# A change to a kernel

A Trainium2 kernel in Tile. Each change is traced through the code before it is run; then its result is given, and at the end why.

## The inputs

From the reference program:

~~~python
D_MODEL = 1024
BATCH = 1
SEQ = 1024
DEPTH = 2
CHUNK = 64
N_MIXERS = 2
N_S5_LAYERS = (DEPTH + 1) // 2
N_SGU_LAYERS = DEPTH // 2
BRANCH = D_MODEL
S5_GROUP = 16
S5_GROUPS = BRANCH // S5_GROUP
S5_STATE = 64
SGU_BLOCK = 128
SGU_HEADS = 8
SGU_HEAD_DIM = BRANCH // SGU_HEADS
RMS_EPS = 1e-6
LN_EPS = 1e-5
DT_MIN = 1e-3
DT_MAX = 1e-1
RE_CLIP = -1e-4
kernel_name = "hybrid_s5_gmlp_streaming_trunk"
_first_inputs = setup_inputs
_narrow_inputs = setup_inputs
~~~

## The kernel

This version passes the check below. Parts that the changes do not touch are left out, as marked.

~~~python
import math
from contextlib import ExitStack
import numpy as np
import concourse.bass as bass
import concourse.tile as tile
from concourse import mybir
from concourse.masks import make_identity
from concourse._compat import with_exitstack
F32 = mybir.dt.float32
F32R = mybir.dt.float32r
I32 = mybir.dt.int32
AF = mybir.ActivationFunctionType
ALU = mybir.AluOpType
PSUM = bass.MemoryType.PSUM
DRAM = bass.MemoryType.DRAM
P = 128
D = 1024
KT = D // P
G = 64
HG = 16
NS = 64
L = 8
NC = D // L
NH = NC - 1 + HG
HALF = 512
MAGIC = 12582912.0
START = 4
RATE = (25, 20)
LAG = {"tab": -1, "gen": 0, "pe": 1, "cs": 1, "in": 3, "state": 5, "toep": 6, "out": 8, "toep2": 2, "out2": 0}
DIRECT = 7
EARLY = 3
EC = 2
MMB = 4
PREP = 0
MINB = {"wn": 2, "b0": 2, "wt": 2, "cs": 2, "us": 2, "hh": 2}
RMS_EPS = 1e-6
LN_EPS = 1e-5
RE_CLIP = -1e-4
def split_const(value, bits, parts):
    out = []
    rest = value
    for _ in range(parts - 1):
        e = math.floor(math.log2(abs(rest)))
        q = 2.0 ** (e - bits + 1)
        c = math.floor(rest / q) * q
        out.append(c)
        rest -= c
    out.append(float(np.float32(rest)))
    return out
@with_exitstack
def trunk(ctx, tc, x, norm_g, final_g, s5_w_in, A_re, A_im, log_dt, B_re, B_im, C_re, C_im,
          s5_D, w_glu, b_glu, s5_w_out, sgu_w_in, ln_g, ln_b, w_s, b_s, sgu_w_out, out):
    nc = tc.nc
    V, S, GP, T, Q = nc.vector, nc.scalar, nc.gpsimd, nc.tensor, nc.sync
    x2 = x[0]
    o2 = out[0]
    const = ctx.enter_context(tc.tile_pool(name="const", bufs=1))
    wsp = ctx.enter_context(tc.tile_pool(name="ws", bufs=2))
    stp = ctx.enter_context(tc.tile_pool(name="st", bufs=2))
    smp = ctx.enter_context(tc.tile_pool(name="small", bufs=2))
    psp = ctx.enter_context(tc.tile_pool(name="ps", bufs=1, space=PSUM))
    drp = ctx.enter_context(tc.tile_pool(name="dr", bufs=1, space=DRAM))
    ident = const.tile([P, P], F32, name="ident")
    make_identity(nc, ident)
    def mmps():
        return psp.tile([P, HALF], F32, name="mm", tag="mm", bufs=MMB)
    aux_n = [0]
    def auxps():
        aux_n[0] += 1
        return psp.tile([P, HALF], F32, name="aux", tag="aux", bufs=8 - MMB)
    rawp = []
    raw_n = [0]
    def raw_tile(shape):
        raw_n[0] += 1
        return rawp[raw_n[0] % len(rawp)].tile(shape, F32, name="raw", tag="raw")
    def mm3(ps, a, b, first, last):
        (ah, al), (bh, bl) = a, b
        T.matmul(ps, lhsT=ah, rhs=bh, start=first, stop=False)
        T.matmul(ps, lhsT=ah, rhs=bl, start=False, stop=False)
        T.matmul(ps, lhsT=al, rhs=bh, start=False, stop=last)
    def sub_hi(eng, lo, src, hi):
        eng.tensor_tensor(lo, src, hi.bitcast(F32), ALU.subtract)
    def rsqrt(v, w=1):
        y, t, q = (smp.tile([P, w], F32, name=f"rs_{c}{w}") for c in "ytq")
        def square_by_v():
            if w == 1:
                V.scalar_tensor_tensor(t, y, y[:, 0:1], v, ALU.mult, ALU.mult)
            else:
                V.tensor_tensor(t, y, y, ALU.mult)
                V.tensor_tensor(t, t, v, ALU.mult)
        V.tensor_scalar(y.bitcast(I32), v.bitcast(I32), -0.5, 1597463007.0, ALU.mult, ALU.add)
        square_by_v()
        V.scalar_tensor_tensor(y, t, -3.0, y, ALU.add, ALU.mult)
        square_by_v()
        V.tensor_scalar(q, t, -0.01171875, 0.15625, ALU.mult, ALU.add)
        V.tensor_tensor(q, q, t, ALU.mult)
        V.scalar_tensor_tensor(y, q, -0.9375, y, ALU.add, ALU.mult)
        return y
    def load_w(src, col0, lo_eng=None, raw=None):
        if raw is None:
            raw = raw_tile([P, KT, P])
        Q.dma_start(raw, src[:, col0:col0 + P].rearrange("(k p) c -> p k c", p=P))
        hi = wsp.tile([P, KT, P], F32R, name="w_hi", tag="hi")
        lo = wsp.tile([P, KT, P], F32R, name="w_lo", tag="lo")
        S.activation(hi, raw, AF.Copy)
        sub_hi(lo_eng or V, lo, raw, hi)
        return hi, lo
    def project(ps, w, a, half):
        hi, lo = w
        mh, ml = a
        cs = slice(half * HALF, (half + 1) * HALF)
        for k in range(KT):
            mm3(ps, (hi[:, k], lo[:, k]), (mh(k)[:, cs], ml(k)[:, cs]), k == 0, k == KT - 1)
    def load_panel(src, col0, hi, lo, c0, lo_eng=None):
        for kc in range(KT // 2):
            raw = raw_tile([P, 2, HALF])
            Q.dma_start(raw, src[2 * kc * P:2 * (kc + 1) * P, col0:col0 + HALF].rearrange("(k p) c -> p k c", p=P))
            for i in range(2):
                h = hi(2 * kc + i)[:, c0:c0 + HALF]
                S.activation(h, raw[:, i], AF.Copy)
                sub_hi(lo_eng or V, lo(2 * kc + i)[:, c0:c0 + HALF], raw[:, i], h)
    def apply_panel(ps, a, n, hi, lo, c0):
        ahi, alo = a
        ns = slice(n * P, (n + 1) * P)
        for k in range(KT):
            mm3(ps, (ahi(k, ns), alo(k, ns)), (hi(k)[:, c0:c0 + HALF], lo(k)[:, c0:c0 + HALF]), k == 0, k == KT - 1)
    def cmul(eng, orr, oi, ar, ai, br, bi, t):
        eng.tensor_tensor(orr, ar, br, ALU.mult)
        eng.tensor_tensor(t, ai, bi, ALU.mult)
        eng.tensor_tensor(orr, orr, t, ALU.subtract)
        eng.tensor_tensor(oi, ar, bi, ALU.mult)
        eng.tensor_tensor(t, ai, br, ALU.mult)
        eng.tensor_tensor(oi, oi, t, ALU.add)
    A = ctx.enter_context(tc.tile_pool(name="A", bufs=1))
    ahi = A.tile([P, KT, D], F32R, name="ahi")
    alo = A.tile([P, KT, D], F32R, name="alo")
    def a_hi(k):
        return ahi[:, k]
    def a_lo(k):
        return alo[:, k]
    a_ops = (a_hi, a_lo)
    g0 = const.tile([P, KT], F32, name="g0")
    bglu = const.tile([P, KT], F32, name="bglu")
    rawp.append(ctx.enter_context(tc.tile_pool(name="raw1", bufs=1, side="right")))
    held_cm = tc.tile_pool(name="held", bufs=1)
    held = held_cm.__enter__()
    per_cm = tc.tile_pool(name="per", bufs=1, side="right")
    per = per_cm.__enter__()
    tmp_cm = tc.tile_pool(name="ptmp", bufs=1, side="right")
    ptmp = tmp_cm.__enter__()
    xp_cm = tc.tile_pool(name="xp", bufs=1, side="right")
    xp = xp_cm.__enter__()
    xh = [xp.tile([P, 4, D], F32, name=f"xh{h}") for h in range(2)]
    dr = [xp.tile([P, 4, P], F32, name=f"dr{h}") for h in range(2)]
    def load_x(half, b0, b1, c0, c1):
        Q.dma_start(xh[half][:, b0:b1, c0:c1],
                    x2[half * HALF + b0 * P:half * HALF + b1 * P, c0:c1].rearrange("(b p) c -> p b c", p=P))
    def x_norm(half):
        junk = xp.tile([P, D], F32, name="junk")
        ss, v = xp.tile([P, 4], F32, name=f"ss{half}"), xp.tile([P, 4], F32, name=f"v{half}")
        for b in range(4):
            S.activation(junk, xh[half][:, b], AF.Square, accum_out=ss[:, b:b + 1])
        V.tensor_scalar(v, ss, 1.0 / D, RMS_EPS, ALU.mult, ALU.add)
        r = rsqrt(v, 4)
        for b in range(4):
            V.tensor_scalar(dr[half][:, b], ident, r[:, b:b + 1], None, ALU.mult)
    def x_tiles(half, ks):
        for k in ks:
            ps = mmps() if half == 0 and 4 <= k < 7 else auxps()
            for b in range(4):
                T.matmul(ps[:, b * P:(b + 1) * P], lhsT=xh[half][:, b, k * P:(k + 1) * P], rhs=dr[half][:, b],
                         start=True, stop=True)
            hv = ahi[:, k, half * HALF:(half + 1) * HALF]
            S.activation(hv, ps, AF.Copy, scale=g0[:, k:k + 1])
            V.scalar_tensor_tensor(alo[:, k, half * HALF:(half + 1) * HALF], ps, g0[:, k:k + 1], hv.bitcast(F32),
                                   ALU.mult, ALU.subtract)
    n_tmp = [0]
    def tmp(shape=(P, G), dt=F32):
        n_tmp[0] += 1
        return ptmp.tile(list(shape), dt, name=f"t{n_tmp[0]}")
    anat = tmp((G, 4, NS))
    ldt = tmp()
    bn = tmp((P, G, HG))
    bs = tmp((P, G, HG))
    cnat = xp.tile([P, KT, 3, NS], F32, name="cnat")
    dskip = held.tile([P, KT], F32, name="dskip")
    kpad = [held.tile([P, (2 * L - 1) * HG], F32, name=f"kpad{i}") for i in range(2)]
    eyej = held.tile([P, HG], F32, name="eyej")
    def load_params():
        for r in range(2):
            Q.dma_start(anat[:, r], A_re[0])
            Q.dma_start(anat[:, 2 + r], A_im[0])
        Q.dma_start(ldt, log_dt[0].partition_broadcast(P))
        Q.dma_start(bn[0:NS], B_re[0].rearrange("g p h -> p g h"))
        Q.dma_start(bn[NS:P], B_im[0].rearrange("g p h -> p g h"))
        for i, src in enumerate((C_re, C_im, C_re)):
            Q.dma_start(cnat[:, :, i], src[0].rearrange("g h p -> (g h) p").rearrange("(t r) p -> r t p", r=P))
        Q.dma_start(bs[0:NS], bn[NS:P])
        Q.dma_start(bs[NS:P], bn[0:NS])
        Q.dma_start(dskip, s5_D[0].rearrange("(b p) -> p b", p=P))
    ar, ai = tmp(), tmp()
    def a_params():
        ps = auxps()
        T.transpose(ps[:, 0:G], anat[:, 0:2].rearrange("p a b -> p (a b)"), ident[0:G, 0:G])
        T.transpose(ps[:, G:2 * G], anat[:, 2:4].rearrange("p a b -> p (a b)"), ident[0:G, 0:G])
        V.tensor_scalar(ar, ps[:, 0:G], RE_CLIP, None, ALU.min)
        V.tensor_copy(ai, ps[:, G:2 * G])
    def s5_params():
        ts, stt, tt = V.tensor_scalar, V.scalar_tensor_tensor, V.tensor_tensor
# ... lines 210 to 249 left out
        ea = held.tile([P, 2, G], F32, name="ea")
# ... lines 251 to 254 left out
        tv = th[:, 0:G].rearrange("p (b u g) -> p b u g", u=2, g=4)
# ... lines 256 to 260 left out
        n, nh, nl, r = tmp(sh2), tmp(sh2), tmp(sh2), tmp(sh2)
# ... lines 262 to 301 left out
        eb = per.tile([P, 2, 32, 17], F32, name="eb")
        ea16 = per.tile([P, 2, 32, 8], F32, name="ea16")
        te = xp.tile([P, 32, 8], F32, name="te")
        for e, size, lo in ((eb, 17, G), (ea16, 8, G + 32)):
# ... lines 306 to 310 left out
            while k < size - 1:
# ... lines 312 to 316 left out
                k += w
        for kp in kpad:
            GP.memset(kp[:, 0:(L - 1) * HG], 0.0)
        tt(eyej, ident[:, 0:HG], ident[:, HG:2 * HG], ALU.add)
        for i in range(2, P // HG):
            tt(eyej, eyej, ident[:, i * HG:(i + 1) * HG], ALU.add)
        lp = tmp((P, 2, G, L))
        mu = tmp((P, 2, G, L))
        t1, tb = tmp(), tmp((P, G, 4))
        GP.memset(lp[:, 0, :, 0], 1.0)
        GP.memset(lp[:, 1, :, 0], 0.0)
# ... lines 328 to 330 left out
        den, nr, br, bi = tmp(), tmp(), tmp(), tmp()
# ... lines 332 to 363 left out
        b0, b1 = tmp((P, G, HG)), tmp((P, G, HG))
        shb = [P, G, HG]
        GP.tensor_tensor(b0, br.unsqueeze(2).broadcast_to(shb), bn, ALU.mult)
        GP.tensor_tensor(b1, bi.unsqueeze(2).broadcast_to(shb), bs, ALU.mult)
        GP.tensor_tensor(b0, b0, b1, ALU.add)
        Q.dma_start(b_d.rearrange("b p x -> p b x"), b0.rearrange("p (b g) h -> p b (g h)", g=8))
        return dict(dt=dskip, ea=ea, eb=eb, ea16=ea16)
    sg_d = [drp.tile([P, D], F32, name=f"sg_d{i}") for i in range(8)]
    p_d = [drp.tile([P, D], F32, name=f"p_d{i}") for i in range(8)]
    x1_d = [drp.tile([P, D], F32, name=f"x1_d{i}") for i in range(8)]
    u_d = [drp.tile([8, HG, L, NC], F32, name=f"u_d{i}") for i in range(8)]
    y_d = [drp.tile([8, HG, L, NC], F32, name=f"y_d{i}") for i in range(8)]
    t_d = [drp.tile([8, HG, L, P], F32, name=f"t_d{i}") for i in range(8)]
    g_d = drp.tile([KT, P, 6 * P], F32, name="g_d")
    b_d = drp.tile([KT, P, P], F32, name="b_d")
    in_w, in_st = {}, {}
    def in_mm(i, half):
        ps = mmps()
        project(ps, in_w[i], a_ops, half)
        return ps
    def in_out(i, half, ps):
        if half == 0:
            in_st[i] = stp.tile([P, D], F32, name="stage", tag="st")
        st = in_st[i]
        hs = slice(half * HALF, (half + 1) * HALF)
        if i < 8:
            V.tensor_copy(st.rearrange("p (m c) -> p m c", m=L)[:, ::-1, half * 64:(half + 1) * 64],
                          ps.rearrange("p (c m) -> p m c", m=L))
        else:
            S.activation(st[:, hs], ps, AF.Silu)
        if half == 1:
            if i < 8:
                S.dma_start(u_d[i].rearrange("g j m c -> (g j) (m c)"), st)
            else:
                S.dma_start(sg_d[i - 8], st)
    def in_half(i, half):
        in_out(i, half, in_mm(i, half))
    warm = smp.tile([P, 1], F32, name="warm")
    GP.memset(warm, 0.0)
    S.activation(warm, warm, AF.Square)
    for b in range(4):
        load_x(0, b, b + 1, 0, D)
    Q.dma_start(g0, norm_g[0].rearrange("(k p) -> p k", p=P))
    in_w[0] = load_w(s5_w_in[0], 0)
    load_x(1, 0, 2, 0, D)
    load_x(1, 2, 4, 0, D)
    in_w[1] = load_w(s5_w_in[0], P, raw=xp.tile([P, KT, P], F32, name="raw_x"))
    load_params()
    Q.dma_start(bglu, b_glu[0].rearrange("(k p) -> p k", p=P))
    x_norm(0)
    x_tiles(0, range(KT))
    p00 = in_mm(0, 0)
    x_norm(1)
    a_params()
    in_out(0, 0, p00)
    in_half(1, 0)
    x_tiles(1, range(KT))
    p01 = in_mm(0, 1)
    in_out(0, 1, p01)
    in_w[2] = load_w(s5_w_in[0], 2 * P, GP)
    in_half(1, 1)
    prm = s5_params()
    xp_cm.__exit__(None, None, None)
    tmp_cm.__exit__(None, None, None)
    wk_cm = tc.tile_pool(name="wk", bufs=1, reuse_waits="tile")
    wk = wk_cm.__enter__()
    gen_cm = tc.tile_pool(name="gen", bufs=1, side="right", reuse_waits="tile")
    wg = gen_cm.__enter__()
    UG = 4
    U4 = [P, UG, NC]
    tabs, wns, wts, xns, b0s, css, ksb, tts, us, ysb, hhs, gps = ({} for _ in range(12))
    def gen_tab(b):
        e = wg.tile([P, 2, UG, 8, 16], F32, name="e", bufs=nb["e"])
        sh = [P, UG, 8, 16]
        b_r, b_i = (prm["eb"][:, i, b * UG:(b + 1) * UG, 0:16].unsqueeze(2).broadcast_to(sh) for i in range(2))
        a_r, a_i = (prm["ea16"][:, i, b * UG:(b + 1) * UG].unsqueeze(3).broadcast_to(sh) for i in range(2))
        t = wg.tile(sh, F32, name="et")
        cmul(GP, e[:, 0], e[:, 1], a_r, a_i, b_r, b_i, t)
        tabs[b] = e.rearrange("p r g a b -> p r g (a b)")
    def load_g(b):
        gps[b] = wg.tile([P, 6 * P], F32, name="gp", bufs=nb["gp"])
        Q.dma_start(gps[b], g_d[b])
        b0s[b] = wk.tile([P, 8, HG], F32, name="b0", bufs=nb["b0"])
        Q.dma_start(b0s[b].rearrange("p g h -> p (g h)"), b_d[b])
    def gen(u):
        os_ = slice((u % 2) * UG, (u % 2) * UG + UG)
        sh = [P, UG, HG, L]
        tmpv = wg.tile(sh, F32, name="gtmp")
        g = gps[u // 2]
        ca, cb, bn, bs = (g[:, i * P:(i + 1) * P].rearrange("p (g h) -> p g h", h=HG)[:, os_] for i in range(4))
        lp, mu = ([g[:, i * P + r * 64:i * P + (r + 1) * 64].rearrange("p (g l) -> p g l", l=L)[:, os_] for r in range(2)]
                  for i in (4, 5))
        def outer(dst, pw, first, second):
            V.tensor_tensor(dst, pw[0].unsqueeze(2).broadcast_to(sh), first.unsqueeze(3).broadcast_to(sh), ALU.mult)
            V.tensor_tensor(tmpv, pw[1].unsqueeze(2).broadcast_to(sh), second.unsqueeze(3).broadcast_to(sh), ALU.mult)
            V.tensor_tensor(dst, dst, tmpv, ALU.add)
        wns[u] = wg.tile(sh, F32, name="wn", bufs=nb["wn"])
        outer(wns[u], mu, bn, bs)
        xns[u] = wk.tile(sh, F32, name="xn", bufs=nb["xn"])
        outer(xns[u], lp, ca, cb)
    def gen_pe(u):
        wn = wns[u]
        ps = auxps()
        for i in range(UG):
            T.transpose(ps[:, i * P:(i + 1) * P], wn[:, i].rearrange("p j m -> p (j m)"), ident)
        wt = wk.tile([P, UG, P], F32, name="wt", bufs=nb["wt"])
        S.activation(wt.rearrange("p g c -> p (g c)"), ps, AF.Copy)
        wts[u] = wt
        if u // 2 >= DIRECT:
            b, o = u // 2, (u % 2) * UG
            ps = auxps()
            for i in range(UG):
                T.matmul(ps[:, i * HG:(i + 1) * HG], lhsT=xns[u][:, i].rearrange("p h d -> p (h d)"), rhs=b0s[b][:, o + i],
                         start=True, stop=True)
            if o == 0:
                ksb[b] = wk.tile([P, 8, HG], F32, name="ksb", bufs=nb["ksb"])
            S.activation(ksb[b][:, o:o + UG].rearrange("p g j -> p (g j)"), ps[:, 0:UG * HG], AF.Copy)
    def load_cs(u):
        b = u // 2
        r0 = (u % 2) * NS
        cs_ = css[u] = wk.tile([P, 2, UG, NC], F32, name="cs", bufs=nb["cs"])
        for r in range(2):
            Q.dma_start(cs_[r * NS:(r + 1) * NS], tabs[b][r0:r0 + NS])
    def gen_toep(b):
        kp = kpad[b % 2]
        ps = auxps()
        T.transpose(ps[:, 0:P], ksb[b].rearrange("p g j -> p (g j)"), ident)
        kv = kp[:, (L - 1) * HG:]
        S.activation(kv.rearrange("p (d h) -> p h d", h=HG), ps[:, 0:P].rearrange("p (h d) -> p h d", d=L), AF.Copy)
        V.scalar_tensor_tensor(kv[:, 0:HG], eyej, prm["dt"][:, b:b + 1], kv[:, 0:HG], ALU.mult, ALU.add)
        Q.dma_start(t_d[b].rearrange("g j m x -> (g j) m x"),
                    bass.AP(kp.tensor, kp.offset, [kp.ap[0], (HG, L), (1, P)]))
        traw = wk.tile([P, 8, P], F32, name="traw", bufs=1)
        Q.dma_start(traw, t_d[b].rearrange("g j m x -> (j m) g x"))
        tts[b] = wk.tile([P, 8, HG, L], F32, name="toep", bufs=nb["toep"])
        for q in range(2):
            S.activation(tts[b][:, q * UG:(q + 1) * UG],
                         traw[:, q * UG:(q + 1) * UG].rearrange("p g (l h) -> p g h l", h=HG), AF.Copy)
    def ssm_in(u):
        b, o = u // 2, (u % 2) * UG
        us[u] = wk.tile(U4, F32, name="us", bufs=nb["us"])
        Q.dma_start(us[u], u_d[b][o:o + UG].rearrange("g j m c -> (j m) g c"))
        wt, uu = wts[u], us[u]
        co, si = css[u][:, 0], css[u][:, 1]
        ps = auxps()
        for i in range(UG):
            T.matmul(ps[:, i * P:(i + 1) * P], lhsT=wt[:, i], rhs=uu[:, i], start=True, stop=True)
        s0 = wk.tile(U4, F32, name="s0", bufs=2)
        s1 = wk.tile(U4, F32, name="s1", bufs=2)
        pv = ps.rearrange("p (g c) -> p g c", g=UG)
        S.activation(s1[0:NS], pv[NS:P], AF.Copy)
        S.activation(s1[NS:P], pv[0:NS], AF.Copy, scale=-1.0)
        S.activation(s0, pv, AF.Copy)
        GP.tensor_tensor(s1, s1, si, ALU.mult)
        GP.tensor_tensor(s0, s0, co, ALU.mult)
        V.tensor_tensor(s0, s0, s1, ALU.add)
        gg = s0
        for i in range(UG):
            g = u * UG + i
            V.tensor_tensor_scan(gg[:, i], prm["ea"][:, 1, g:g + 1].to_broadcast([P, NC]), s0[:, i], 0.0,
                                 ALU.mult, ALU.add)
        gw = s1
        S.activation(gw[0:NS], gg[NS:P], AF.Copy, scale=-1.0)
        S.activation(gw[NS:P], gg[0:NS], AF.Copy)
        hh = hhs[u] = wk.tile([P, UG, NH], F32, name="hh", bufs=nb["hh"])
        if b < DIRECT:
            S.activation(hh[:, :, NC - 1:NH], b0s[b][:, o:o + UG], AF.Copy)
        hv = hh[:, :, 0:NC - 1]
        GP.tensor_tensor(hv, gg[:, :, 0:NC - 1], co[:, :, 0:NC - 1], ALU.mult)
        V.tensor_tensor(gw, gw, si, ALU.mult)
        V.tensor_tensor(hv, hv, gw[:, :, 0:NC - 1], ALU.add)
    def state_out(u):
        b, o = u // 2, (u % 2) * UG
        xn, hh = xns[u], hhs[u]
        ysb[u] = wk.tile(U4, F32, name="ysb", bufs=nb["ysb"])
        merged = b < DIRECT
        if merged and o == 0:
            ksb[b] = wk.tile([P, 8, HG], F32, name="ksb", bufs=nb["ksb"])
        nh = NH if merged else NC - 1
        GP.memset(ysb[u][:, :, 0:1], 0.0)
        for q in range(2):
            ps = auxps()
            for i in range(2):
                T.matmul(ps[:, i * nh:(i + 1) * nh], lhsT=xn[:, 2 * q + i].rearrange("p h d -> p (h d)"), rhs=hh[:, 2 * q + i, 0:nh],
                         start=True, stop=True)
            pv = ps[:, 0:2 * nh].rearrange("p (g c) -> p g c", c=nh)
            if merged:
                S.activation(ksb[b][:, o + 2 * q:o + 2 * q + 2], pv[:, :, NC - 1:NH], AF.Copy)
            S.activation(ysb[u][:, 2 * q:2 * q + 2, 1:NC], pv[:, :, 0:NC - 1], AF.Copy)
    def ssm_out(u):
        b, o = u // 2, (u % 2) * UG
        tt_, uu, yy = tts[b], us[u], ysb[u].rearrange("p g c -> p (g c)")
        ps = auxps()
        for i in range(UG):
            T.matmul(ps[:, i * P:(i + 1) * P], lhsT=tt_[:, o + i].rearrange("p h l -> p (h l)"), rhs=uu[:, i], start=True, stop=True)
        V.tensor_tensor(yy, ps, yy, ALU.add)
        S.dma_start(y_d[b][o:o + UG].rearrange("g h l c -> (h l) g c"), ysb[u])
    todo = []
    for i in range(2, 16):
        todo.append((2 * i, 0, "w", i + 1))
        for half in range(2):
            todo.append((2 * i + half, 3, "half", (i, half)))
    for u in range(16):
        t0 = START + u * RATE[0] // RATE[1]
        tb = START + (u - u % 2) * RATE[0] // RATE[1]
        todo.append((t0 + LAG["gen"], 6, "gen", u))
        todo.append((t0 + LAG["pe"], 5, "pe", u))
        todo.append((t0 + LAG["cs"], 5.5, "cs", u))
        todo.append((t0 + LAG["in"], 1, "in", u))
        todo.append((t0 + LAG["state"], 4, "state", u))
        to = max(t0 + LAG["state"], START + (u | 1) * RATE[0] // RATE[1] + LAG["toep2"] + 1) + LAG["out2"]
        todo.append((START + (u | 1) * RATE[0] // RATE[1] + LAG["out"] if u // 2 < DIRECT else to, 4.5, "out", u))
        if u % 2 == 0:
            todo.append((t0 + LAG["tab"], 7, "tab", u // 2))
            todo.append((t0 - 1, 6, "gp", u // 2))
        else:
            todo.append((t0 + LAG["toep" if u // 2 < DIRECT else "toep2"], 2, "toep", u // 2))
    t_gen = START + 15 * RATE[0] // RATE[1] + max(LAG["pe"], LAG["cs"])
    todo.append((t_gen, 8, "shut", None))
    for k in range(EARLY):
        todo.append((max([t_gen] + [e[0] for e in todo if e[2:] == ("out", 2 * k + 1)]) + PREP, 9, "prep", k))
    todo.sort(key=lambda e: e[:2])
    when = {(e[2], e[3]): n for n, e in enumerate(todo)}
    def most(start, end, count):
        spans = [(when[start(i)], when[end(i)]) for i in range(count)]
        return max(sum(1 for a, b in spans if a <= t <= b) for t in range(len(todo)))
    nb = {
        "wn": most(lambda u: ("gen", u), lambda u: ("pe", u), 16),
        "b0": most(lambda b: ("gp", b), lambda b: ("in", 2 * b + 1), 8),
        "xn": most(lambda u: ("gen", u), lambda u: ("state", u), 16),
        "wt": most(lambda u: ("pe", u), lambda u: ("in", u), 16),
        "gp": most(lambda b: ("gp", b), lambda b: ("gen", 2 * b + 1), 8),
        "e": most(lambda b: ("tab", b), lambda b: ("cs", 2 * b + 1), 8),
        "cs": most(lambda u: ("cs", u), lambda u: ("in", u), 16),
        "hh": most(lambda u: ("in", u), lambda u: ("state", u), 16),
        "ksb": most(lambda b: ("state" if b < DIRECT else "pe", 2 * b), lambda b: ("toep", b), 8),
        "toep": most(lambda b: ("toep", b), lambda b: ("out", 2 * b + 1), 8),
        "us": most(lambda u: ("in", u), lambda u: ("out", u), 16),
        "ysb": most(lambda u: ("state", u), lambda u: ("out", u), 16),
    }
    for t in nb:
        nb[t] = max(nb[t], MINB.get(t, 1))
    def put_w(i):
        in_w[i] = load_w(s5_w_in[0], i * P) if i < 16 else load_w(w_glu[0], 0)
    b_pool, bh, bl = [], {}, {}
    c_n = [0]
    def ctile(dt=F32, shape=(P, D)):
        c_n[0] += 1
        i = c_n[0] % (8 if len(b_pool) > 1 else EC)
        return b_pool[0 if i < EC else 1].tile(list(shape), dt, name="c", tag=f"c{i}")
    def btile(k, kind, dt=F32R, shape=(P, D)):
        return b_pool[0 if k < EARLY else 1].tile(list(shape), dt, name=f"{kind}{k}", tag=f"{kind}{k}")
    def b_hi(k):
        return bh[k]
    def b_lo(k):
        return bl[k]
    def open_b(_=None):
        gen_cm.__exit__(None, None, None)
        per_cm.__exit__(None, None, None)
        b_pool.append(ctx.enter_context(tc.tile_pool(name="B0", bufs=1, side="right", reuse_waits="tile")))
    def prep(k):
        yt = ctile()
        Q.dma_start(yt, y_d[k].rearrange("g h l c -> (g h) (l c)"))
        gt = ctile()
        bh[k], bl[k] = btile(k, "hi"), btile(k, "lo")
        for half in range(2):
            hs = slice(half * HALF, (half + 1) * HALF)
            gy = gt[:, hs]
            S.activation(gy.rearrange("p (c l) -> p c l", l=L),
                         yt.rearrange("p (l c) -> p c l", l=L)[:, half * 64:(half + 1) * 64], AF.Gelu_apprx_tanh)
            V.tensor_copy(bh[k][:, hs], gy)
            sub_hi(V, bl[k][:, hs], gy, bh[k][:, hs])
        sgt = ctile()
        Q.dma_start(sgt, sg_d[k])
        V.tensor_tensor(sgt, gt, sgt, ALU.mult)
        Q.dma_start(p_d[k], sgt)
    run = {"shut": open_b, "prep": prep, "w": put_w, "half": lambda a: in_half(*a), "gen": gen, "pe": gen_pe, "state": state_out, "cs": load_cs, "gp": load_g, "in": ssm_in, "out": ssm_out,
           "tab": gen_tab, "toep": gen_toep}
    for e in todo:
        run[e[2]](e[3])
    wk_cm.__exit__(None, None, None)
    held_cm.__exit__(None, None, None)
    b_pool.append(ctx.enter_context(tc.tile_pool(name="B1", bufs=1, side="right", reuse_waits="tile")))
    late = ctx.enter_context(tc.tile_pool(name="late", bufs=1, side="right", reuse_waits="tile"))
    rawp.append(ctx.enter_context(tc.tile_pool(name="raw2", bufs=1, side="right", reuse_waits="tile")))
    w_next = in_w[16]
    for k in range(EARLY, KT):
        prep(k)
    b_ops = (b_hi, b_lo)
    for i in range(KT):
        w = w_next
        if i < KT - 1:
            w_next = load_w(w_glu[0], (i + 1) * P)
        sig, yv = ctile(), ctile()
        Q.dma_start(yv, p_d[i])
        for half in range(2):
# ... lines 660 to 666 left out
    gb = late.tile([P, D], F32, name="gb")
    Q.dma_start(gb, norm_g[1].partition_broadcast(P))
    def aslice(k, ns):
        return ahi[:, k, ns]
    def alslice(k, ns):
        return alo[:, k, ns]
    x1 = []
    sq = late.tile([P, 2, KT], F32, name="sq")
    ms = late.tile([P, KT], F32, name="ms")
    def first_half():
        V.tensor_scalar(ms, sq[:, 0], 1.0 / D, RMS_EPS, ALU.mult, ALU.add)
    def second_half(n):
        v = smp.tile([P, 1], F32, name="var")
        V.scalar_tensor_tensor(v, sq[:, 1, n:n + 1], 1.0 / D, ms[:, n:n + 1], ALU.mult, ALU.add)
        return v
# ... lines 682 to 686 left out
    def turn(n):
        for q in range(2):
            ps = auxps()
            for i in range(4):
                T.transpose(ps[:, i * P:(i + 1) * P], xrs[n][:, (q * 4 + i) * P:(q * 4 + i + 1) * P], ident)
            pv = ps.rearrange("p (k c) -> p k c", k=4)
            hv = ahi[:, q * 4:(q + 1) * 4, n * P:(n + 1) * P]
            S.activation(hv, pv, AF.Copy)
            sub_hi(V, alo[:, q * 4:(q + 1) * 4, n * P:(n + 1) * P], pv, hv)
    for half in range(2):
        hs = slice(half * HALF, (half + 1) * HALF)
# ... lines 698 to 702 left out
        for n in range(KT):
# ... lines 704 to 706 left out
            xr = stp.tile([P, D], F32, name="xr", tag="st")
# ... lines 708 to 720 left out
    def u_half(h, half):
        ps = mmps()
        project(ps, ws_l[h], a_ops, half)
        S.activation(us_[h][:, half * HALF:(half + 1) * HALF], ps, AF.Gelu_apprx_tanh)
# ... lines 725 to 731 left out
        for half in range(2):
            u_half(h, half)
    wtm = late.tile([P, 8, P], F32, name="wtm")
    wsn = stp.tile([P, 8, P], F32, name="wsn", tag="st")
    Q.dma_start(wsn, w_s[0].rearrange("h t s -> t h s"))
    GP.affine_select(wsn, wsn, pattern=[[0, 8], [-1, P]], compare_op=ALU.is_ge, fill=0.0, base=0, channel_multiplier=1)
    for q in range(2):
        ps = auxps()
# ... lines 740 to 742 left out
    lng = stp.tile([P, D], F32, name="lng", tag="st")
    lnb = stp.tile([P, D], F32, name="lnb", tag="st")
    Q.dma_start(lng, ln_g[0].partition_broadcast(P))
    Q.dma_start(lnb, ln_b[0].partition_broadcast(P))
    stats = [late.tile([P, 8, 6], F32, name=f"stats{n}") for n in range(8)]
    for half in range(2):
# ... lines 749 to 758 left out
        for n in range(KT):
# ... lines 760 to 768 left out
            if half == 1:
                mv = smp.tile([P, 2], F32, name="mv")
                V.bn_aggr(mv, stats[n])
                v = smp.tile([P, 1], F32, name="var")
# ... lines 773 to 778 left out
    bsb_ = late.tile([P, D], F32, name="bsb", tag="bsb")
# ... lines 780 to 789 left out
        for half in range(2):
# ... lines 791 to 805 left out
    gb2 = late.tile([P, D], F32, name="gb2", tag="gb")
# ... lines 807 to 811 left out
    for half in range(2):
        hs = slice(half * HALF, (half + 1) * HALF)
# ... lines 814 to 816 left out
        for n in range(KT):
# ... lines 818 to 820 left out
            xr = stp.tile([P, D], F32, name="xo", tag="st")
# ... lines 822 to 832 left out
_INS = ["x", "norm_g", "final_g", "s5_w_in", "s5_A_re", "s5_A_im", "s5_log_dt", "s5_B_re", "s5_B_im", "s5_C_re",
        "s5_C_im", "s5_D", "s5_w_glu", "s5_b_glu", "s5_w_out", "sgu_w_in", "sgu_ln_g", "sgu_ln_b", "sgu_w_s", "sgu_b_s",
        "sgu_w_out"]
def kernel(**inputs):
# ... lines 837 to 843 left out
    for name in _INS:
        a = _np.ascontiguousarray(inputs[name])
        arrays[f"in_{name}"] = a
        args.append(nc.dram_tensor(f"in_{name}", a.shape, _mybir.dt.from_np(a.dtype), kind="ExternalInput").ap())
    args.append(nc.dram_tensor("out_0", (1, D, D), F32, kind="ExternalOutput").ap())
# ... lines 849 to 853 left out
~~~

## The check

Each version is built for the chip and then run in the instruction-level simulator with its race detector on. The run must end, and the outputs must be finite and agree with the reference within bounds. A version can fail by a data race, a semaphore race, a deadlock, NaN or inf, wrong values, a read of memory that it has not written, or a refusal by the build. The simulator fills memory that was never written with NaN and refuses most reads of bytes that still belong to an earlier tile. Tile gives a tile its slot at its first write; tiles of one tag take their slots in the order in which the code first writes them, while other ready work may be reordered; a deadlock over slots is found when the kernel is built.

## Change 1, to the kernel above

~~~diff
--- before.py
+++ after.py
@@ -21,18 +21,16 @@
 NS = 64
 L = 8
 NC = D // L
-NH = NC - 1 + HG
 HALF = 512
 MAGIC = 12582912.0
 START = 4
 RATE = (25, 20)
-LAG = {"tab": -1, "gen": 0, "pe": 1, "cs": 1, "in": 3, "state": 5, "toep": 6, "out": 8, "toep2": 2, "out2": 0}
-DIRECT = 7
+LAG = {"tab": -1, "gen": 0, "pe": 1, "toep": 2, "cs": 1, "in": 3, "out": 5}
+JR = 32
 EARLY = 3
 EC = 2
-MMB = 4
 PREP = 0
-MINB = {"wn": 2, "b0": 2, "wt": 2, "cs": 2, "us": 2, "hh": 2}
+MINB = {"wn": 2, "b0": 2, "wt": 2, "cs": 2, "us": 2, "hh": 2, "toep": 2}
 RMS_EPS = 1e-6
 LN_EPS = 1e-5
 RE_CLIP = -1e-4
@@ -62,12 +60,14 @@
     drp = ctx.enter_context(tc.tile_pool(name="dr", bufs=1, space=DRAM))
     ident = const.tile([P, P], F32, name="ident")
     make_identity(nc, ident)
+    banks, bank_n = {"mm": [0, 1], "aux": [2, 3, 4, 5, 6, 7]}, {}
+    def bank(kind):
+        n = bank_n[kind] = bank_n.get(kind, -1) + 1
+        return psp.tile([P, HALF], F32, name=kind, tag=f"bank{banks[kind][n % len(banks[kind])]}")
     def mmps():
-        return psp.tile([P, HALF], F32, name="mm", tag="mm", bufs=MMB)
-    aux_n = [0]
+        return bank("mm")
     def auxps():
-        aux_n[0] += 1
-        return psp.tile([P, HALF], F32, name="aux", tag="aux", bufs=8 - MMB)
+        return bank("aux")
     rawp = []
     raw_n = [0]
     def raw_tile(shape):
@@ -151,10 +151,21 @@
     xp_cm = tc.tile_pool(name="xp", bufs=1, side="right")
     xp = xp_cm.__enter__()
     xh = [xp.tile([P, 4, D], F32, name=f"xh{h}") for h in range(2)]
-    dr = [xp.tile([P, 4, P], F32, name=f"dr{h}") for h in range(2)]
+    rb = held.tile([P, D], F32, name="rb")
+    ones = xp.tile([P, P], F32, name="ones")
+    GP.memset(ones, 1.0)
     def load_x(half, b0, b1, c0, c1):
         Q.dma_start(xh[half][:, b0:b1, c0:c1],
                     x2[half * HALF + b0 * P:half * HALF + b1 * P, c0:c1].rearrange("(b p) c -> p b c", p=P))
+    def x_tiles(half, ks):
+        for k in ks:
+            ps = auxps()
+            for b in range(4):
+                T.transpose(ps[:, b * P:(b + 1) * P], xh[half][:, b, k * P:(k + 1) * P], ident)
+            hv = ahi[:, k, half * HALF:(half + 1) * HALF]
+            S.activation(hv, ps, AF.Copy, scale=g0[:, k:k + 1])
+            V.scalar_tensor_tensor(alo[:, k, half * HALF:(half + 1) * HALF], ps, g0[:, k:k + 1], hv.bitcast(F32),
+                                   ALU.mult, ALU.subtract)
     def x_norm(half):
         junk = xp.tile([P, D], F32, name="junk")
         ss, v = xp.tile([P, 4], F32, name=f"ss{half}"), xp.tile([P, 4], F32, name=f"v{half}")
@@ -162,18 +173,12 @@
             S.activation(junk, xh[half][:, b], AF.Square, accum_out=ss[:, b:b + 1])
         V.tensor_scalar(v, ss, 1.0 / D, RMS_EPS, ALU.mult, ALU.add)
         r = rsqrt(v, 4)
+        ps = auxps()
         for b in range(4):
-            V.tensor_scalar(dr[half][:, b], ident, r[:, b:b + 1], None, ALU.mult)
-    def x_tiles(half, ks):
-        for k in ks:
-            ps = mmps() if half == 0 and 4 <= k < 7 else auxps()
-            for b in range(4):
-                T.matmul(ps[:, b * P:(b + 1) * P], lhsT=xh[half][:, b, k * P:(k + 1) * P], rhs=dr[half][:, b],
-                         start=True, stop=True)
-            hv = ahi[:, k, half * HALF:(half + 1) * HALF]
-            S.activation(hv, ps, AF.Copy, scale=g0[:, k:k + 1])
-            V.scalar_tensor_tensor(alo[:, k, half * HALF:(half + 1) * HALF], ps, g0[:, k:k + 1], hv.bitcast(F32),
-                                   ALU.mult, ALU.subtract)
+            dr = xp.tile([P, P], F32, name="dr", tag="dr", bufs=2)
+            V.tensor_scalar(dr, ident, r[:, b:b + 1], None, ALU.mult)
+            T.matmul(ps[:, b * P:(b + 1) * P], lhsT=ones, rhs=dr, start=True, stop=True)
+        S.activation(rb[:, half * HALF:(half + 1) * HALF], ps, AF.Copy)
     n_tmp = [0]
     def tmp(shape=(P, G), dt=F32):
         n_tmp[0] += 1
@@ -183,7 +188,7 @@
     bn = tmp((P, G, HG))
     bs = tmp((P, G, HG))
     cnat = xp.tile([P, KT, 3, NS], F32, name="cnat")
-    dskip = held.tile([P, KT], F32, name="dskip")
+    dskip = held.tile([P, 16], F32, name="dskip")
     kpad = [held.tile([P, (2 * L - 1) * HG], F32, name=f"kpad{i}") for i in range(2)]
     eyej = held.tile([P, HG], F32, name="eyej")
     def load_params():
@@ -197,7 +202,9 @@
             Q.dma_start(cnat[:, :, i], src[0].rearrange("g h p -> (g h) p").rearrange("(t r) p -> r t p", r=P))
         Q.dma_start(bs[0:NS], bn[NS:P])
         Q.dma_start(bs[NS:P], bn[0:NS])
-        Q.dma_start(dskip, s5_D[0].rearrange("(b p) -> p b", p=P))
+        GP.memset(dskip, 0.0)
+        for i in range(4):
+            Q.dma_start(dskip[i * JR:i * JR + HG], s5_D[0].rearrange("(u g j) -> g j u", g=4, j=HG)[i])
     ar, ai = tmp(), tmp()
     def a_params():
         ps = auxps()
@@ -317,9 +324,9 @@
                 k += w
         for kp in kpad:
             GP.memset(kp[:, 0:(L - 1) * HG], 0.0)
-        tt(eyej, ident[:, 0:HG], ident[:, HG:2 * HG], ALU.add)
-        for i in range(2, P // HG):
-            tt(eyej, eyej, ident[:, i * HG:(i + 1) * HG], ALU.add)
+        tt(eyej, ident[:, 0:HG], ident[:, JR:JR + HG], ALU.add)
+        for i in range(2, P // JR):
+            tt(eyej, eyej, ident[:, i * JR:i * JR + HG], ALU.add)
         lp = tmp((P, 2, G, L))
         mu = tmp((P, 2, G, L))
         t1, tb = tmp(), tmp((P, G, 4))
@@ -361,21 +368,23 @@
                 o = i * P + r * 8 * L
                 Q.dma_start(g_d[:, :, o:o + 8 * L].rearrange("b p x -> p b x"),
                             src[:, r].rearrange("p (b g) l -> p b (g l)", g=8))
-        b0, b1 = tmp((P, G, HG)), tmp((P, G, HG))
+        b0, b1 = tmp((P, G, JR)), tmp((P, G, HG))
         shb = [P, G, HG]
-        GP.tensor_tensor(b0, br.unsqueeze(2).broadcast_to(shb), bn, ALU.mult)
+        bv = b0[:, :, 0:HG]
+        GP.memset(b0[:, :, HG:JR], 0.0)
+        GP.tensor_tensor(bv, br.unsqueeze(2).broadcast_to(shb), bn, ALU.mult)
         GP.tensor_tensor(b1, bi.unsqueeze(2).broadcast_to(shb), bs, ALU.mult)
-        GP.tensor_tensor(b0, b0, b1, ALU.add)
+        GP.tensor_tensor(bv, bv, b1, ALU.add)
         Q.dma_start(b_d.rearrange("b p x -> p b x"), b0.rearrange("p (b g) h -> p b (g h)", g=8))
         return dict(dt=dskip, ea=ea, eb=eb, ea16=ea16)
     sg_d = [drp.tile([P, D], F32, name=f"sg_d{i}") for i in range(8)]
-    p_d = [drp.tile([P, D], F32, name=f"p_d{i}") for i in range(8)]
     x1_d = [drp.tile([P, D], F32, name=f"x1_d{i}") for i in range(8)]
     u_d = [drp.tile([8, HG, L, NC], F32, name=f"u_d{i}") for i in range(8)]
     y_d = [drp.tile([8, HG, L, NC], F32, name=f"y_d{i}") for i in range(8)]
-    t_d = [drp.tile([8, HG, L, P], F32, name=f"t_d{i}") for i in range(8)]
+    t_d = [drp.tile([4, JR, L, P], F32, name=f"t_d{i}") for i in range(16)]
+    p_d = [drp.tile([P, D], F32, name=f"p_d{i}") for i in range(8)]
     g_d = drp.tile([KT, P, 6 * P], F32, name="g_d")
-    b_d = drp.tile([KT, P, P], F32, name="b_d")
+    b_d = drp.tile([KT, P, 8 * JR], F32, name="b_d")
     in_w, in_st = {}, {}
     def in_mm(i, half):
         ps = mmps()
@@ -387,9 +396,10 @@
         st = in_st[i]
         hs = slice(half * HALF, (half + 1) * HALF)
         if i < 8:
-            V.tensor_copy(st.rearrange("p (m c) -> p m c", m=L)[:, ::-1, half * 64:(half + 1) * 64],
-                          ps.rearrange("p (c m) -> p m c", m=L))
+            V.tensor_tensor(st.rearrange("p (m c) -> p m c", m=L)[:, ::-1, half * 64:(half + 1) * 64],
+                            ps.rearrange("p (c m) -> p m c", m=L), rb[:, hs].rearrange("p (c m) -> p m c", m=L), ALU.mult)
         else:
+            V.tensor_tensor(ps, ps, rb[:, hs], ALU.mult)
             S.activation(st[:, hs], ps, AF.Silu)
         if half == 1:
             if i < 8:
@@ -402,23 +412,25 @@
     GP.memset(warm, 0.0)
     S.activation(warm, warm, AF.Square)
     for b in range(4):
-        load_x(0, b, b + 1, 0, D)
+        load_x(0, b, b + 1, 0, HALF)
     Q.dma_start(g0, norm_g[0].rearrange("(k p) -> p k", p=P))
     in_w[0] = load_w(s5_w_in[0], 0)
+    load_x(0, 0, 2, HALF, D)
+    load_x(0, 2, 4, HALF, D)
+    in_w[1] = load_w(s5_w_in[0], P, raw=xp.tile([P, KT, P], F32, name="raw_x"))
     load_x(1, 0, 2, 0, D)
     load_x(1, 2, 4, 0, D)
-    in_w[1] = load_w(s5_w_in[0], P, raw=xp.tile([P, KT, P], F32, name="raw_x"))
     load_params()
     Q.dma_start(bglu, b_glu[0].rearrange("(k p) -> p k", p=P))
-    x_norm(0)
     x_tiles(0, range(KT))
     p00 = in_mm(0, 0)
-    x_norm(1)
     a_params()
+    x_norm(0)
     in_out(0, 0, p00)
     in_half(1, 0)
     x_tiles(1, range(KT))
     p01 = in_mm(0, 1)
+    x_norm(1)
     in_out(0, 1, p01)
     in_w[2] = load_w(s5_w_in[0], 2 * P, GP)
     in_half(1, 1)
@@ -431,7 +443,8 @@
     wg = gen_cm.__enter__()
     UG = 4
     U4 = [P, UG, NC]
-    tabs, wns, wts, xns, b0s, css, ksb, tts, us, ysb, hhs, gps = ({} for _ in range(12))
+    tabs, wns, wts, xns, b0s, css, tts, us, hhs, gps, gqs = ({} for _ in range(11))
+    banks.update(aux=[2, 3], rot=[4, 5], gq=[6], tv=[7])
     def gen_tab(b):
         e = wg.tile([P, 2, UG, 8, 16], F32, name="e", bufs=nb["e"])
         sh = [P, UG, 8, 16]
@@ -443,121 +456,94 @@
     def load_g(b):
         gps[b] = wg.tile([P, 6 * P], F32, name="gp", bufs=nb["gp"])
         Q.dma_start(gps[b], g_d[b])
-        b0s[b] = wk.tile([P, 8, HG], F32, name="b0", bufs=nb["b0"])
+        gqs[b] = bank("gq")
+        S.activation(gqs[b][:, 0:2 * P], gps[b][:, 4 * P:6 * P], AF.Copy)
+        b0s[b] = wk.tile([P, 8, JR], F32, name="b0", bufs=nb["b0"])
         Q.dma_start(b0s[b].rearrange("p g h -> p (g h)"), b_d[b])
     def gen(u):
         os_ = slice((u % 2) * UG, (u % 2) * UG + UG)
         sh = [P, UG, HG, L]
-        tmpv = wg.tile(sh, F32, name="gtmp")
-        g = gps[u // 2]
+        g, gq = gps[u // 2], gqs[u // 2]
         ca, cb, bn, bs = (g[:, i * P:(i + 1) * P].rearrange("p (g h) -> p g h", h=HG)[:, os_] for i in range(4))
-        lp, mu = ([g[:, i * P + r * 64:i * P + (r + 1) * 64].rearrange("p (g l) -> p g l", l=L)[:, os_] for r in range(2)]
-                  for i in (4, 5))
+        lp, mu = ([gq[:, i * P + r * 64:i * P + (r + 1) * 64].rearrange("p (g l) -> p g l", l=L)[:, os_] for r in range(2)]
+                  for i in (0, 1))
         def outer(dst, pw, first, second):
+            tv = bank("tv").rearrange("p (g h l) -> p g h l", g=UG, h=HG)
             V.tensor_tensor(dst, pw[0].unsqueeze(2).broadcast_to(sh), first.unsqueeze(3).broadcast_to(sh), ALU.mult)
-            V.tensor_tensor(tmpv, pw[1].unsqueeze(2).broadcast_to(sh), second.unsqueeze(3).broadcast_to(sh), ALU.mult)
-            V.tensor_tensor(dst, dst, tmpv, ALU.add)
+            V.tensor_tensor(tv, pw[1].unsqueeze(2).broadcast_to(sh), second.unsqueeze(3).broadcast_to(sh), ALU.mult)
+            V.tensor_tensor(dst, tv, dst, ALU.add)
         wns[u] = wg.tile(sh, F32, name="wn", bufs=nb["wn"])
         outer(wns[u], mu, bn, bs)
         xns[u] = wk.tile(sh, F32, name="xn", bufs=nb["xn"])
         outer(xns[u], lp, ca, cb)
     def gen_pe(u):
-        wn = wns[u]
+        wn, o = wns[u], (u % 2) * UG
         ps = auxps()
         for i in range(UG):
             T.transpose(ps[:, i * P:(i + 1) * P], wn[:, i].rearrange("p j m -> p (j m)"), ident)
         wt = wk.tile([P, UG, P], F32, name="wt", bufs=nb["wt"])
         S.activation(wt.rearrange("p g c -> p (g c)"), ps, AF.Copy)
         wts[u] = wt
-        if u // 2 >= DIRECT:
-            b, o = u // 2, (u % 2) * UG
-            ps = auxps()
-            for i in range(UG):
-                T.matmul(ps[:, i * HG:(i + 1) * HG], lhsT=xns[u][:, i].rearrange("p h d -> p (h d)"), rhs=b0s[b][:, o + i],
-                         start=True, stop=True)
-            if o == 0:
-                ksb[b] = wk.tile([P, 8, HG], F32, name="ksb", bufs=nb["ksb"])
-            S.activation(ksb[b][:, o:o + UG].rearrange("p g j -> p (g j)"), ps[:, 0:UG * HG], AF.Copy)
+        ps = auxps()
+        for i in range(UG):
+            T.matmul(ps[i * JR:(i + 1) * JR, 0:P], lhsT=b0s[u // 2][:, o + i], rhs=xns[u][:, i].rearrange("p h d -> p (h d)"),
+                     start=True, stop=True)
+        kp = kpad[u % 2]
+        kv = kp[:, (L - 1) * HG:]
+        S.activation(kv.rearrange("p (d h) -> p h d", h=HG), ps[:, 0:P].rearrange("p (h d) -> p h d", d=L), AF.Copy)
+        V.scalar_tensor_tensor(kv[:, 0:HG], eyej, prm["dt"][:, u:u + 1], kv[:, 0:HG], ALU.mult, ALU.add)
+        Q.dma_start(t_d[u].rearrange("g j m x -> (g j) m x"),
+                    bass.AP(kp.tensor, kp.offset, [kp.ap[0], (HG, L), (1, P)]))
     def load_cs(u):
         b = u // 2
         r0 = (u % 2) * NS
         cs_ = css[u] = wk.tile([P, 2, UG, NC], F32, name="cs", bufs=nb["cs"])
         for r in range(2):
             Q.dma_start(cs_[r * NS:(r + 1) * NS], tabs[b][r0:r0 + NS])
-    def gen_toep(b):
-        kp = kpad[b % 2]
-        ps = auxps()
-        T.transpose(ps[:, 0:P], ksb[b].rearrange("p g j -> p (g j)"), ident)
-        kv = kp[:, (L - 1) * HG:]
-        S.activation(kv.rearrange("p (d h) -> p h d", h=HG), ps[:, 0:P].rearrange("p (h d) -> p h d", d=L), AF.Copy)
-        V.scalar_tensor_tensor(kv[:, 0:HG], eyej, prm["dt"][:, b:b + 1], kv[:, 0:HG], ALU.mult, ALU.add)
-        Q.dma_start(t_d[b].rearrange("g j m x -> (g j) m x"),
-                    bass.AP(kp.tensor, kp.offset, [kp.ap[0], (HG, L), (1, P)]))
-        traw = wk.tile([P, 8, P], F32, name="traw", bufs=1)
-        Q.dma_start(traw, t_d[b].rearrange("g j m x -> (j m) g x"))
-        tts[b] = wk.tile([P, 8, HG, L], F32, name="toep", bufs=nb["toep"])
-        for q in range(2):
-            S.activation(tts[b][:, q * UG:(q + 1) * UG],
-                         traw[:, q * UG:(q + 1) * UG].rearrange("p g (l h) -> p g h l", h=HG), AF.Copy)
+    def gen_toep(u):
+        traw = wk.tile([P, UG, P], F32, name="traw", bufs=2)
+        Q.dma_start(traw, t_d[u][:, 0:HG].rearrange("g j m x -> (j m) g x"))
+        tts[u] = wk.tile([P, UG, HG, L], F32, name="toep", bufs=nb["toep"])
+        S.activation(tts[u], traw.rearrange("p g (l h) -> p g h l", h=HG), AF.Copy)
     def ssm_in(u):
         b, o = u // 2, (u % 2) * UG
         us[u] = wk.tile(U4, F32, name="us", bufs=nb["us"])
         Q.dma_start(us[u], u_d[b][o:o + UG].rearrange("g j m c -> (j m) g c"))
         wt, uu = wts[u], us[u]
         co, si = css[u][:, 0], css[u][:, 1]
-        ps = auxps()
+        ps = bank("rot")
         for i in range(UG):
             T.matmul(ps[:, i * P:(i + 1) * P], lhsT=wt[:, i], rhs=uu[:, i], start=True, stop=True)
-        s0 = wk.tile(U4, F32, name="s0", bufs=2)
         s1 = wk.tile(U4, F32, name="s1", bufs=2)
+        gg = wk.tile(U4, F32, name="gg", bufs=2)
         pv = ps.rearrange("p (g c) -> p g c", g=UG)
         S.activation(s1[0:NS], pv[NS:P], AF.Copy)
         S.activation(s1[NS:P], pv[0:NS], AF.Copy, scale=-1.0)
-        S.activation(s0, pv, AF.Copy)
         GP.tensor_tensor(s1, s1, si, ALU.mult)
-        GP.tensor_tensor(s0, s0, co, ALU.mult)
-        V.tensor_tensor(s0, s0, s1, ALU.add)
-        gg = s0
+        V.tensor_tensor(pv, pv, co, ALU.mult)
+        V.tensor_tensor(pv, pv, s1, ALU.add)
         for i in range(UG):
             g = u * UG + i
-            V.tensor_tensor_scan(gg[:, i], prm["ea"][:, 1, g:g + 1].to_broadcast([P, NC]), s0[:, i], 0.0,
+            V.tensor_tensor_scan(gg[:, i], prm["ea"][:, 1, g:g + 1].to_broadcast([P, NC]), pv[:, i], 0.0,
                                  ALU.mult, ALU.add)
-        gw = s1
+        gw = bank("rot").rearrange("p (g c) -> p g c", g=UG)
         S.activation(gw[0:NS], gg[NS:P], AF.Copy, scale=-1.0)
         S.activation(gw[NS:P], gg[0:NS], AF.Copy)
-        hh = hhs[u] = wk.tile([P, UG, NH], F32, name="hh", bufs=nb["hh"])
-        if b < DIRECT:
-            S.activation(hh[:, :, NC - 1:NH], b0s[b][:, o:o + UG], AF.Copy)
-        hv = hh[:, :, 0:NC - 1]
-        GP.tensor_tensor(hv, gg[:, :, 0:NC - 1], co[:, :, 0:NC - 1], ALU.mult)
+        hh = hhs[u] = wk.tile(U4, F32, name="hh", bufs=nb["hh"])
+        GP.tensor_tensor(hh, gg, co, ALU.mult)
         V.tensor_tensor(gw, gw, si, ALU.mult)
-        V.tensor_tensor(hv, hv, gw[:, :, 0:NC - 1], ALU.add)
-    def state_out(u):
-        b, o = u // 2, (u % 2) * UG
-        xn, hh = xns[u], hhs[u]
-        ysb[u] = wk.tile(U4, F32, name="ysb", bufs=nb["ysb"])
-        merged = b < DIRECT
-        if merged and o == 0:
-            ksb[b] = wk.tile([P, 8, HG], F32, name="ksb", bufs=nb["ksb"])
-        nh = NH if merged else NC - 1
-        GP.memset(ysb[u][:, :, 0:1], 0.0)
-        for q in range(2):
-            ps = auxps()
-            for i in range(2):
-                T.matmul(ps[:, i * nh:(i + 1) * nh], lhsT=xn[:, 2 * q + i].rearrange("p h d -> p (h d)"), rhs=hh[:, 2 * q + i, 0:nh],
-                         start=True, stop=True)
-            pv = ps[:, 0:2 * nh].rearrange("p (g c) -> p g c", c=nh)
-            if merged:
-                S.activation(ksb[b][:, o + 2 * q:o + 2 * q + 2], pv[:, :, NC - 1:NH], AF.Copy)
-            S.activation(ysb[u][:, 2 * q:2 * q + 2, 1:NC], pv[:, :, 0:NC - 1], AF.Copy)
+        V.tensor_tensor(hh, gw, hh, ALU.add)
     def ssm_out(u):
         b, o = u // 2, (u % 2) * UG
-        tt_, uu, yy = tts[b], us[u], ysb[u].rearrange("p g c -> p (g c)")
+        tt_, uu, xn, hh = tts[u], us[u], xns[u], hhs[u]
         ps = auxps()
         for i in range(UG):
-            T.matmul(ps[:, i * P:(i + 1) * P], lhsT=tt_[:, o + i].rearrange("p h l -> p (h l)"), rhs=uu[:, i], start=True, stop=True)
-        V.tensor_tensor(yy, ps, yy, ALU.add)
-        S.dma_start(y_d[b][o:o + UG].rearrange("g h l c -> (h l) g c"), ysb[u])
+            T.matmul(ps[:, i * P:(i + 1) * P], lhsT=tt_[:, i].rearrange("p h l -> p (h l)"), rhs=uu[:, i], start=True, stop=False)
+            T.matmul(ps[:, i * P + 1:(i + 1) * P], lhsT=xn[:, i].rearrange("p h d -> p (h d)"), rhs=hh[:, i, 0:NC - 1],
+                     start=False, stop=True)
+        ysb = wk.tile(U4, F32, name="ysb", bufs=2)
+        S.activation(ysb.rearrange("p g c -> p (g c)"), ps, AF.Copy)
+        S.dma_start(y_d[b][o:o + UG].rearrange("g h l c -> (h l) g c"), ysb)
     todo = []
     for i in range(2, 16):
         todo.append((2 * i, 0, "w", i + 1))
@@ -565,19 +551,11 @@
             todo.append((2 * i + half, 3, "half", (i, half)))
     for u in range(16):
         t0 = START + u * RATE[0] // RATE[1]
-        tb = START + (u - u % 2) * RATE[0] // RATE[1]
-        todo.append((t0 + LAG["gen"], 6, "gen", u))
-        todo.append((t0 + LAG["pe"], 5, "pe", u))
-        todo.append((t0 + LAG["cs"], 5.5, "cs", u))
-        todo.append((t0 + LAG["in"], 1, "in", u))
-        todo.append((t0 + LAG["state"], 4, "state", u))
-        to = max(t0 + LAG["state"], START + (u | 1) * RATE[0] // RATE[1] + LAG["toep2"] + 1) + LAG["out2"]
-        todo.append((START + (u | 1) * RATE[0] // RATE[1] + LAG["out"] if u // 2 < DIRECT else to, 4.5, "out", u))
+        for what, rank in (("gen", 6), ("pe", 5), ("toep", 2), ("cs", 5.5), ("in", 1), ("out", 4.5)):
+            todo.append((t0 + LAG[what], rank, what, u))
         if u % 2 == 0:
             todo.append((t0 + LAG["tab"], 7, "tab", u // 2))
             todo.append((t0 - 1, 6, "gp", u // 2))
-        else:
-            todo.append((t0 + LAG["toep" if u // 2 < DIRECT else "toep2"], 2, "toep", u // 2))
     t_gen = START + 15 * RATE[0] // RATE[1] + max(LAG["pe"], LAG["cs"])
     todo.append((t_gen, 8, "shut", None))
     for k in range(EARLY):
@@ -589,22 +567,20 @@
         return max(sum(1 for a, b in spans if a <= t <= b) for t in range(len(todo)))
     nb = {
         "wn": most(lambda u: ("gen", u), lambda u: ("pe", u), 16),
-        "b0": most(lambda b: ("gp", b), lambda b: ("in", 2 * b + 1), 8),
-        "xn": most(lambda u: ("gen", u), lambda u: ("state", u), 16),
+        "b0": most(lambda b: ("gp", b), lambda b: ("pe", 2 * b + 1), 8),
+        "xn": most(lambda u: ("gen", u), lambda u: ("out", u), 16),
         "wt": most(lambda u: ("pe", u), lambda u: ("in", u), 16),
         "gp": most(lambda b: ("gp", b), lambda b: ("gen", 2 * b + 1), 8),
         "e": most(lambda b: ("tab", b), lambda b: ("cs", 2 * b + 1), 8),
         "cs": most(lambda u: ("cs", u), lambda u: ("in", u), 16),
-        "hh": most(lambda u: ("in", u), lambda u: ("state", u), 16),
-        "ksb": most(lambda b: ("state" if b < DIRECT else "pe", 2 * b), lambda b: ("toep", b), 8),
-        "toep": most(lambda b: ("toep", b), lambda b: ("out", 2 * b + 1), 8),
+        "hh": most(lambda u: ("in", u), lambda u: ("out", u), 16),
+        "toep": most(lambda u: ("toep", u), lambda u: ("out", u), 16),
         "us": most(lambda u: ("in", u), lambda u: ("out", u), 16),
-        "ysb": most(lambda u: ("state", u), lambda u: ("out", u), 16),
     }
     for t in nb:
         nb[t] = max(nb[t], MINB.get(t, 1))
     def put_w(i):
-        in_w[i] = load_w(s5_w_in[0], i * P) if i < 16 else load_w(w_glu[0], 0)
+        in_w[i] = load_w(s5_w_in[0], i * P, GP) if i < 16 else load_w(w_glu[0], 0)
     b_pool, bh, bl = [], {}, {}
     c_n = [0]
     def ctile(dt=F32, shape=(P, D)):
@@ -637,7 +613,7 @@
         Q.dma_start(sgt, sg_d[k])
         V.tensor_tensor(sgt, gt, sgt, ALU.mult)
         Q.dma_start(p_d[k], sgt)
-    run = {"shut": open_b, "prep": prep, "w": put_w, "half": lambda a: in_half(*a), "gen": gen, "pe": gen_pe, "state": state_out, "cs": load_cs, "gp": load_g, "in": ssm_in, "out": ssm_out,
+    run = {"shut": open_b, "prep": prep, "w": put_w, "half": lambda a: in_half(*a), "gen": gen, "pe": gen_pe, "cs": load_cs, "gp": load_g, "in": ssm_in, "out": ssm_out,
            "tab": gen_tab, "toep": gen_toep}
     for e in todo:
         run[e[2]](e[3])
@@ -650,6 +626,7 @@
     for k in range(EARLY, KT):
         prep(k)
     b_ops = (b_hi, b_lo)
+    banks.update(mm=[0, 1, 2, 3], aux=[4, 5, 6, 7])
     for i in range(KT):
         w = w_next
         if i < KT - 1:
~~~

### Trace

1. Hunks in order.
- Constants: `NH`, `DIRECT`, `MMB` go; `JR = 32`; new `LAG`, `MINB`.
- `bank(kind)`: PSUM tags `bank0`..`bank7`, one slot each; mm [0,1], aux [2..7].
- `dr` list replaced by `rb` (held, [P,D]) and `ones`; `x_tiles` transposes raw x; `x_norm` builds `rb` through an aux bank.
- `dskip` becomes [P,16], memset plus four DMAs; `eyej` sums four blocks; `b0` becomes [P,G,32].
- `t_d` becomes 16 × [4,32,8,128]; `b_d` rows 256 wide.
- `in_out` multiplies by `rb`; x loads split; `x_norm` moved after `in_mm`.
- Banks regrouped: aux [2,3], rot [4,5], gq [6], tv [7].
- `load_g` copies lp, mu into PSUM; `outer` uses a tv bank.
- `gen_pe` builds the kernel rows and writes `t_d[u]`; `gen_toep` is per u.
- `ssm_in` works in PSUM; `state_out` merges into `ssm_out`.
- Schedule, `nb`, `put_w` (GP), final banks mm [0..3], aux [4..7].

2. Opening slots. `x_tiles(0)` takes aux n=0..7: banks 2..7, 2, 3, each released by its `S.activation` and `V.scalar_tensor_tensor`. `p00` holds bank0 while `a_params` (bank4) and `x_norm(0)` (bank5) run; neither needs an mm bank. `in_half(1, 0)` takes bank1; `p01` takes bank0 after `in_out(0, 0, p00)`. `x_norm(0)` writes `rb[:, 0:512]` before `in_out(0, 0)`, and `x_norm(1)` writes 512:1024 before `in_out(0, 1)`. The loads of half 0 cover blocks 0..3 over columns 0:512, then 512:1024. No cycle and no unwritten read.

3. Normalisation. `ones.T @ diag(r_b)` puts r of token b·128+t in column t of every partition, so `rb[p, token]` is the factor. `project` yields features on partitions and tokens on columns, so scaling afterwards equals scaling before. Four `start=True` matmuls on disjoint columns clear bits only; data stays. `V.tensor_tensor(ps, ps, rb...)` names the PSUM tile once as input, with `rb` in SBUF.

4. SBUF growth. `rb` adds 4 KiB in `held`. `b0` doubles from 4 to 8 KiB in `ptmp`. `xp` drops 4 KiB of `dr` and gains 1.5 KiB. The phase total cannot be formed, since lines 210 to 363 are partly left out.

5. Schedule. t0 = 4 + 25u//20: 4, 5, 6, 7, 9, 10, ..., 22 for u=15. Is the single gq bank free in time? `gp(b+1)` sits at t0(2b+2)−1 with rank 6; `gen(2b+1)` sits at t0(2b+1) with rank 6. For b=0 both are (5, 6). The stable sort keeps append order, and u=1 was appended before u=2, so `gen(1)` is traced first. For b=1: gen(3)=7, gp(2)=8. For b=6: gen(13)=20, gp(7)=20, the same tie with the same order. Bank6's last reader precedes the next writer. `toep(u)` at t0+2 follows `pe(u)` at t0+1; `out` at t0+5 follows both it and `in` at t0+3. `xn`, `hh` and `toep` counts now span to `out`.

6. Operands in `outer`. `pw` is in PSUM and `first` in SBUF; `tv` is 4·16·8 = 512 fp32, one bank; `V.tensor_tensor(dst, tv, dst)` has one PSUM input. The Trainium skill, "PSUM — Partial Sum Buffer", allows VectorE one PSUM tensor input and requires 4-byte writes; both hold. Columns 0:256 of `gq` are written and lp, mu read exactly those.

7. The kernel matmul in `gen_pe`: `T.matmul(ps[i * JR:(i + 1) * JR, 0:P], lhsT=b0s[..][:, o + i], ...)`. lhsT is [128,32], output partitions start at 0, 32, 64, 96. Is 96 legal? The Trainium skill, "TensorE: Matmul & The Clock Gate", gives column tiles at 0/32/64/96 taken from the output's start partition. It also carries a warning: its bus table marks quadrant 3 as having a hardware bug, not supported, and its plain column packing is measured with three tiles, although a 4×4 packing is measured too. The statements disagree, so i=3 stays an open risk of refusal. All four have K=128, the same row tile, so sharing one bank is allowed. Each `start=True` touches only its own quadrant. All 128 partitions × 128 columns are written before the copy.

8. Values of that block. Row 32i+j holds K[g=4u+i, j, (h d)], with the (h d) columns in the same order the old transpose gave; rows with j ≥ 16 are zero through `GP.memset(b0[:, :, HG:JR], 0.0)`. `eyej[p,h]` is 1 at p = 32i+h. `dskip[32i+j, u]` = D[64u+16i+j], the channel of group 4u+i. For u=15, i=3, j=15 that is 1023. Rows 16..31 of each block come from the memset. `kpad[u % 2]` reuse is ordered by Tile through the DMA's read.

9. The read back: `t_d[u][:, 0:HG].rearrange("g j m x -> (j m) g x")`. Can j and m merge after the slice? The j step is 8·128 = 1024, m has step 128 and count 8, so they merge into 128 rows of step 128. The g step is 32·1024. All of `t_d[u]` was written by the 128-partition DMA. Closed.

10. `ssm_in`. Two rot calls per u: `ps` always bank4, `gw` always bank5. `ps(u+1)` waits for the scans of u; `gw(u+1)` waits for `V.tensor_tensor(hh, gw, hh)`; both are traced earlier. GP touches `s1`, `si`, `hh`, `gg`, `co`, all SBUF. The scan reads `pv` from PSUM and `ea` from SBUF, one PSUM input; the Trainium skill does not say more about scan operands. `S.activation(gw[0:NS], gg[NS:P])` shifts partitions into PSUM in fp32, both halves written. `V.tensor_tensor(pv, pv, co)` writes `pv` after ScalarE's reads of the same tile, which Tile orders. `hh` is now written over all 128 columns.

11. `ssm_out` accumulation. For i=0 the first matmul (`start=True`) clears bank bits and sets columns 0:128; the second adds on 1:128. For i=1 the clear comes after group 0 is finished, since matmuls run in program order, and group 1 uses 128:256 then 129:256. For i=3: 384:512, then 385:512. Column i·128 keeps the Toeplitz term alone, matching the removed memset of `ysb[:, :, 0:1]`. The output start at an odd fp32 column is 4-byte aligned. The risk is Tile reordering: the `start=True` matmuls of different i write disjoint columns. If i=1's start were issued between i=0's pair, i=0's second matmul would overwrite. All eight write one tile on one engine, and the four first matmuls share inputs ready earlier than `hh`. With `out` two ticks after `in`, `hh` may be late. The printed lines add no explicit edge, so the order rests on Tile keeping same-bank TensorE writes in queue order as traced.

12. Removed waits. `state_out`, `ksb` and `gtmp` go with all their readers. After the loop, mm [0..3] and aux [4..7] reuse tags whose tiles were all read within the loop. Lines 660 onward are partly left out. They had four mm and four aux slots before and have four of each again. During the loop mm falls from four to two, with one held per `in_half`.

13. Weighing. No fault is certain on the printed lines. The open risks, by order met: a build refusal of the matmul output at partition 96 in `gen_pe`; SBUF space; interleaved groups in `ssm_out` giving wrong values. The riskiest new access is `ps[96:128, 0:P]`, supported by the 32-aligned `JR = 32` slices matching a listed tile position. The forecast is a pass with moderate confidence.

Verdict before the run: it passes the check (chance of passing: 57 in 100).

### Result

The version passed the check. It also gave the right result on a Trainium2 chip.

## Why change 1 passed

A near version read memory that it had not written, or went out of bounds:

~~~text
RuntimeError: Attempt to read data for sbuf tensor dskip_109 (id: 20) accessed memory that's partially uninitialized
~~~

From that version to this one (the hunks that bear on the fault; one other is left out):

~~~diff
--- before.py
+++ after.py
@@ -203,4 +203,5 @@
         Q.dma_start(bs[0:NS], bn[NS:P])
         Q.dma_start(bs[NS:P], bn[0:NS])
+        GP.memset(dskip, 0.0)
         for i in range(4):
             Q.dma_start(dskip[i * JR:i * JR + HG], s5_D[0].rearrange("(u g j) -> g j u", g=4, j=HG)[i])
~~~

The most fragile place is the new layout of `dskip`. It is now `[P, 16]`, and the four DMAs into `dskip[i * JR:i * JR + HG]` write partitions 0–15, 32–47, 64–79 and 96–111 only: 64 of 128. The reader in `gen_pe`, `V.scalar_tensor_tensor(kv[:, 0:HG], eyej, prm["dt"][:, u:u + 1], kv[:, 0:HG], ...)`, takes the scalar on all 128 partitions. `GP.memset(dskip, 0.0)` writes the other 64 before that read.

The rule comes from the check and the message: every byte that a VectorE read like this one takes must have been written under that tile's name. It does not help that `eyej` is zero on those rows, or that `t_d[u][:, 0:HG]` drops them later. The near version lacked the memset and stopped with `dskip_109` "partially uninitialized". The message does not name the reader; it is likely that instruction, the only printed read of `dskip`. The passing kernel before the change filled all 128 partitions with one DMA, `"(b p) -> p b"`.

On a chip the stale rows would likely be harmless, since they land in rows j ≥ 16 of `t_d[u]`, which are never read back (not run).

`b0` has the same padding, covered by `GP.memset(b0[:, :, HG:JR], 0.0)`. The matmul output at partition 96 and the paired `start=True`/`start=False` matmuls in `ssm_out` built and gave right values in the simulator and on the chip.

The trace in hindsight. No step's conclusion is found false, but two asides are. Step 10 says that nothing more is stated about scan operands, while the VectorE page says that the compiler back end compares the start partitions of a `tensor_tensor_scan`'s SBUF inputs; here `ea` is the only SBUF input, so nothing turns on it. Step 13 lists its risks "by order met", although SBUF space (step 4) came before the output at partition 96 (step 7). Step 8 decided it: "Rows 16..31 of each block come from the memset" names the closing line, though step 13 ranked other places as riskier. The result settles three doubts for this build: the output at partition 96 (step 7) was accepted and ran right on the chip, SBUF space sufficed (step 4), and the groups in `ssm_out` (step 11) were not interleaved harmfully. Steps 4 and 12 rested on left-out lines. Step 11 rested on a guess about Tile's ordering of the matmuls; the pass shows the order held here, not which mechanism holds it.

To carry over. When a change pads a per-partition tile into 32-partition blocks and fills each block only partly by DMA, list the partitions written against those that each reader spans, pointer scalars included. Where a VectorE reader spans the gap, a memset or another write must cover it, even where the value is multiplied by zero or dropped later.
